# A change to a kernel

A Trainium2 kernel in Tile. Each change is traced through the code before it is run; then its result is given, and at the end why.

## The inputs

From the reference program:

~~~python
D_MODEL = 1024
BATCH = 1
SEQ = 512
DEPTH = 1
HEAD_DIM = 64
MOBA_HEADS = 8
MOBA_BLOCK = 256
MOBA_TOPK = 3
DSA_HEADS = 8
DSA_MAX_TOPK = 256
IDX_HEADS = 8
IDX_DIM = 64
N_GROUPS = 4
EXPERTS_PER_GROUP = 8
N_EXPERTS = N_GROUPS * EXPERTS_PER_GROUP
EXPERT_TOPK = 2
EXPERT_FF = 512
DISPATCH_BLOCK = 256
Q_CHUNK = 128
ROPE_THETA = 10000.0
RMS_EPS = 1e-6
NEG = -1e30
MOBA_WIDTH = MOBA_HEADS * HEAD_DIM
DSA_WIDTH = DSA_HEADS * HEAD_DIM
IDX_SCALE = (IDX_HEADS * IDX_DIM) ** -0.5
IN_SIZES = (MOBA_WIDTH,) * 3 + (DSA_WIDTH,) * 3 + (IDX_HEADS * IDX_DIM, IDX_DIM, IDX_HEADS, D_MODEL, D_MODEL)
IN_COLS = sum(IN_SIZES)
SPLIT_POINTS = tuple(int(v) for v in np.cumsum(IN_SIZES)[:-1])
kernel_name = "hybrid_moba_dsa_hier_moe_block"
_drawn_inputs = setup_inputs
def setup_inputs(seed: int = 0) -> dict:
    key = jax.random.key(seed)
    ks = jax.random.split(key, 16)
    nrm = jax.random.normal
    f32 = jnp.float32
    return {
        "x": nrm(ks[0], (BATCH, SEQ, D_MODEL), f32),
        "g_mix": 1.0 + 0.02 * nrm(ks[1], (DEPTH, D_MODEL), f32),
        "w_in": nrm(ks[2], (DEPTH, D_MODEL, IN_COLS), f32) * D_MODEL ** -0.5,
        "w_proj_a": nrm(ks[3], (DEPTH, MOBA_WIDTH, D_MODEL), f32) * MOBA_WIDTH ** -0.5,
        "w_proj_b": nrm(ks[4], (DEPTH, DSA_WIDTH, D_MODEL), f32) * DSA_WIDTH ** -0.5,
        "w_out": nrm(ks[5], (DEPTH, D_MODEL, D_MODEL), f32) * D_MODEL ** -0.5,
        "g_ffn": 1.0 + 0.02 * nrm(ks[6], (DEPTH, D_MODEL), f32),
        "w_group": nrm(ks[7], (DEPTH, D_MODEL, N_GROUPS), f32) * D_MODEL ** -0.5,
        "b_group": 0.01 * nrm(ks[8], (DEPTH, N_GROUPS), f32),
        "w_expert": nrm(ks[9], (DEPTH, D_MODEL, N_EXPERTS), f32) * D_MODEL ** -0.5,
        "b_expert": 0.01 * nrm(ks[10], (DEPTH, N_EXPERTS), f32),
        "w1": nrm(ks[11], (DEPTH, N_EXPERTS, D_MODEL, EXPERT_FF), f32) * D_MODEL ** -0.5,
        "w3": nrm(ks[12], (DEPTH, N_EXPERTS, D_MODEL, EXPERT_FF), f32) * D_MODEL ** -0.5,
        "w2": nrm(ks[13], (DEPTH, N_EXPERTS, EXPERT_FF, D_MODEL), f32) * EXPERT_FF ** -0.5,
        "g_final": 1.0 + 0.02 * nrm(ks[14], (D_MODEL,), f32),
    }
def setup_inputs(seed=0):
    import zlib
    import numpy as np
    out = dict(_drawn_inputs(seed))
    spreads = {}
    factors = {'g_mix': 2.706, 'b_group': 15.181, 'b_expert': 14.289, 'g_final': 8.255, 'g_ffn': 4.466}
    for name, (base, spread) in spreads.items():
        noise = np.random.default_rng([zlib.crc32(name.encode()), seed]).standard_normal(out[name].shape)
        drawn = base * np.exp(spread * noise) if base else spread * noise
        out[name] = __import__('jax').numpy.asarray(drawn.astype(out[name].dtype))
    for name, factor in factors.items():
        out[name] = (out[name] * factor).astype(out[name].dtype)
    return out
~~~

## The kernel

This version passes the check below. Parts that the changes do not touch are left out, as marked.

~~~python
import math
from contextlib import ExitStack
import numpy as np
import concourse.bass as bass
import concourse.tile as tile
from concourse import mybir
from concourse._compat import with_exitstack
F32 = mybir.dt.float32
F32R = mybir.dt.float32r
BF16 = mybir.dt.bfloat16
I32 = mybir.dt.int32
AF = mybir.ActivationFunctionType
ALU = mybir.AluOpType
AX = mybir.AxisListType
PSUM = bass.MemoryType.PSUM
P = 128
T = 512
D = 1024
NT = T // P
NK = D // P
DH = 64
NH = 8
TOPK = 128
NE = 32
NG = 4
EPG = 8
FF = 512
CAP = 64
CW = 256
EPS = 1e-6
NEG = -1e30
DROP = -3e38
BIGPOS = 1048576.0
IDX_SCALE = (8 * 64) ** -0.5
C_COLS = {}
def _const_block():
    parts = []
    def put(name, a):
        first = sum(p.shape[1] for p in parts)
        C_COLS[name] = (first, a.shape[1])
        parts.append(a.astype(np.float32))
# ... lines 42 to 49 left out
def _rope_block():
    inv = np.power(np.float32(10000.0), -np.arange(0, DH, 2, dtype=np.float32) / np.float32(DH))
    ang = np.arange(T, dtype=np.float32)[None, :] * inv.astype(np.float32)[:, None]
    cs = np.tile(np.cos(ang), (4, 1))
    sn = np.tile(np.sin(ang), (4, 1))
    mask = np.zeros((P, T), np.float32)
    mask[:, T - P:] = np.where(np.arange(P)[None, :] <= np.arange(P)[:, None], 0.0, NEG)
    return np.stack([cs, sn, mask], 1).astype(np.float32)
CONST = _const_block()
ROPE = _rope_block()
CHUNKS = ["qi0", "qi1", "va0", "va1", "qa0", "ka0", "qa1", "ka1", "vb0", "vb1", "qb0", "kb0", "qb1", "kb1",
          "ga0", "ga1", "ga2", "ga3", "gb0", "gb1", "gb2", "gb3"]
BASE = {"qa": 0, "ka": 512, "va": 1024, "qb": 1536, "kb": 2048, "vb": 2560, "qi": 3072, "ki": 3584, "wi": 3648,
        "ga": 3656, "gb": 4680}
def _chunk_cols(name):
    base, n = BASE[name[:2]], int(name[2:])
    if name[0] in "qk":
        heads = base + DH * (4 * n + np.arange(4))[:, None] + np.arange(DH // 2)[None, :]
        return np.concatenate([heads.reshape(-1), heads.reshape(-1) + DH // 2])
    return base + CW * n + np.arange(CW)
N_SLOTS = 14
N_MORE = 3
class Slots:
    def __init__(self):
        self.idle, self.held, self.count = [], {}, 0
    def add(self, pool, n, prefix):
        self.idle += [(pool, f"{prefix}{i}") for i in range(n)]
    def get(self, shape, dtype, name):
        assert self.idle, name
        assert math.prod(shape[1:]) <= 2048, (name, shape)
        place = self.idle.pop(0)
        self.count += 1
        t = place[0].tile(shape, dtype, tag=place[1], name=f"{name}_{self.count}")
        self.held[id(t)] = (place, t)
        return t
    def free(self, *tiles):
        for t in tiles:
            self.idle.append(self.held.pop(id(t))[0])
@with_exitstack
def layer_kernel(ctx: ExitStack, tc: tile.TileContext, xT, x, w_ki, w_ch, w_ab, w_out, g_mix, g_ffn, g_ffnk, g_fin, w_r, b_r,
                 w1, w3, w2, const, rope, out):
    nc = tc.nc
    pe, act, dve, pool, sp = nc.tensor, nc.scalar, nc.vector, nc.gpsimd, nc.sync
    cp = ctx.enter_context(tc.tile_pool(name="cp", bufs=1))
    sm = ctx.enter_context(tc.tile_pool(name="sm", bufs=3))
    big = ctx.enter_context(tc.tile_pool(name="big", bufs=1))
    pm = ctx.enter_context(tc.tile_pool(name="pm", bufs=3, space=PSUM))
    pa = ctx.enter_context(tc.tile_pool(name="pa", bufs=2, space=PSUM))
    pt_ = ctx.enter_context(tc.tile_pool(name="pt_", bufs=2, space=PSUM))
    pb = ctx.enter_context(tc.tile_pool(name="pb", bufs=1, space=PSUM))
    S = Slots()
    S.add(big, N_SLOTS, "s")
    temps = {"r": (ctx.enter_context(tc.tile_pool(name="t2r", bufs=1)), 8)}
    ring, mix = ExitStack(), ExitStack()
    rawp = ring.enter_context(tc.tile_pool(name="rawp", bufs=2, side="right"))
    wp = ring.enter_context(tc.tile_pool(name="wp", bufs=2, side="right"))
    c1 = mix.enter_context(tc.tile_pool(name="c1", bufs=1))
    t2p = mix.enter_context(tc.tile_pool(name="t2p", bufs=1))
    temps["e"], temps["p"] = (t2p, 3), (t2p, 4)
    def t2(shape, dtype=F32, name="t2", tag="r"):
        return temps[tag][0].tile(shape, dtype, tag=tag, name=name, bufs=temps[tag][1])
    def small(shape, name, dtype=F32):
        return sm.tile(shape, dtype, tag=name, name=name)
    def bank(name="mm"):
        return pm.tile([P, 512], F32, tag="mm", name=name)
    def split(hi, lo, raw, eng):
        act.copy(hi, raw)
        eng.tensor_tensor(lo, raw, hi.bitcast(F32), ALU.subtract)
    def load_split(src, cols=CW):
        hi, lo = [wp.tile([P, NK, cols], F32R, tag=n, name=n) for n in ("wh", "wl")]
        for a in range(0, NK, 4):
            raw = rawp.tile([P, 4, cols], F32, tag="raw", name="raw")
            sp.dma_start(out=raw, in_=src[:, a:a + 4])
            split(hi[:, a:a + 4], lo[:, a:a + 4], raw, pool if a else dve)
        return hi, lo
    def load_split_half(src):
        both = S.get([P, 2, 4, CW], F32R, "wab")
        raw = rawp.tile([P, 4, CW], F32, tag="raw", name="raw")
        sp.dma_start(out=raw, in_=src)
        split(both[:, 0], both[:, 1], raw, dve)
        return both
    xg = cp.tile([P, NK], F32, name="xg")
    sp.dma_start(out=xg, in_=g_mix)
# ... lines 133 to 138 left out
        sp.dma_start(out=r, in_=xT[:, k])
# ... lines 140 to 143 left out
    cb = cp.tile([P, CONST.shape[1]], F32, name="cb")
    sp.dma_start(out=cb, in_=const)
    def cst(name):
        a, n = C_COLS[name]
        return cb[:, a:a + n]
    ident, ones = cst("ident"), cst("ones")
    rc = c1.tile([P, 4, T], F32, name="rc")
    cosr, sinr, cmask, rbc = rc[:, 0], rc[:, 1], rc[:, 2], rc[:, 3]
    xtok = [S.get([P, 2, D], F32, "xtok") for _ in range(2)]
    ssq = cp.tile([P, NT], F32, name="ssq")
    rstd = cp.tile([P, NT], F32, name="rstd")
    half = cp.tile([P, NT], F32, name="half")
    dve.memset(half, -0.5)
    junk = S.get([P, 2, D], F32, "junk")
    for t in range(NT):
        xt = xtok[t // 2][:, t % 2]
        sp.dma_start(out=xt, in_=x[t * P:(t + 1) * P])
        act.activation(junk[:, t % 2], xt, AF.Square, accum_out=ssq[:, t:t + 1])
    sp.dma_start(out=rc[:, 0:3], in_=rope)
    dve.tensor_scalar(rstd, ssq, 1.0 / D, EPS, ALU.mult, ALU.add)
    pool.tensor_tensor(rstd, rstd, half, ALU.pow)
    def xk(k, part):
        return (xh if part == 0 else xl)[k // 4][:, k % 4]
    def proj_T(w, col, ps, rows=P):
        hi, lo = w
        for k in range(NK):
            a = hi[:, k, col:col + P]
            pe.matmul(ps, a, xk(k, 0), start=k == 0, stop=False)
            pe.matmul(ps, a, xk(k, 1), start=False, stop=False)
            pe.matmul(ps, lo[:, k, col:col + P], xk(k, 0), start=False, stop=k == NK - 1)
    def rope_apply(na, nb, r1, r2, lo_a, lo_b):
        rows = r1.shape[0]
        t = t2([rows, T], name="rt")
        dve.tensor_tensor(r1, na, cosr[lo_a:lo_a + rows], ALU.mult)
        dve.tensor_tensor(t, nb, sinr[lo_b:lo_b + rows], ALU.mult)
        dve.tensor_tensor(r1, r1, t, ALU.subtract)
        u = t2([rows, T], name="ru")
        dve.tensor_tensor(r2, na, sinr[lo_a:lo_a + rows], ALU.mult)
        dve.tensor_tensor(u, nb, cosr[lo_b:lo_b + rows], ALU.mult)
        dve.tensor_tensor(r2, r2, u, ALU.add)
    def split2(r):
        rows = r.shape[0]
        h = t2([rows, T], F32R, "rh")
        l = t2([rows, T], F32R, "rl")
        split(h, l, r, pool)
        return h, l
    def rope_split(pa_, pb_, rows=P, lo_b=0):
        r1, r2 = t2([rows, T], name="r1"), t2([rows, T], name="r2")
        rope_apply(pa_, pb_, r1, r2, 0, lo_b)
        return split2(r1) + split2(r2)
    def two_blocks(w):
        psa, psb = bank(), bank()
        proj_T(w, 0, psa)
        proj_T(w, P, psb)
        return psa, psb
    def q_quad(name, ps=None):
        psa, psb = ps or two_blocks(load_split(w_ch[CHUNKS.index(name)]))
        qs = S.get([P, 4, T], F32R, "q" + name)
        h1, l1, h2, l2 = rope_split(psa, psb)
        for j in range(4):
            src = slice(32 * j, 32 * j + 32)
            h0, l0 = (0, 64) if j % 2 == 0 else (64, 0)
            for a, r in ((h0, h1), (h0 + 32, h2), (l0, l1), (l0 + 32, l2)):
                move(qs[a:a + 32, j], r[src])
        return qs
    def k_quad(name, klo, ofs):
        psa, psb = two_blocks(load_split(w_ch[CHUNKS.index(name)]))
        ks = S.get([P, 4, T], F32R, "k" + name)
        h1, l1, h2, l2 = rope_split(psa, psb)
        for j in range(4):
            src = slice(32 * j, 32 * j + 32)
            for a, r in ((0, h1), (32, h2), (64, h1), (96, h2)):
                move(ks[a:a + 32, j], r[src])
            a = 64 * (j % 2)
            move(klo[a:a + 32, ofs + j // 2], l1[src])
            move(klo[a + 32:a + 64, ofs + j // 2], l2[src])
        return ks
    def v_proj(name):
# ... lines 222 to 233 left out
        return v
    def move(dst, src):
        sp.dma_start(out=dst.bitcast(F32), in_=src.bitcast(F32))
    kst = S.get([P, 4, T], F32R, "kst")
# ... lines 238 to 240 left out
    rps = pb.tile([P, 512], F32, tag="o", name="rps")
# ... lines 242 to 256 left out
    wi = c1.tile([P, NT, NH], F32, name="wi")
    tp = pt_.tile([P, 512], F32, tag="tr", name="tp")
# ... lines 259 to 263 left out
    for i in range(1, NT):
        bias_b[i] = c1.tile([P, (i + 1) * P], F32, name=f"bias{i}")
    def idx_scores(i):
        n = (i + 1) * P
        sc = bias_b[i]
        for h in range(NH):
            qs = qis[h // 4][:, h % 4, i * P:(i + 1) * P]
            a = 64 * (h % 2)
            ps = pa.tile([P, 512], F32, tag="sc", name="ips")
# ... lines 273 to 278 left out
    def topk_steps(i):
        sc = bias_b[i]
        for _ in range(TOPK // 8):
            m8 = small([P, 8], "m8")
            dve.max(m8, sc)
            dve.match_replace(sc, m8, sc, DROP)
            yield
        dve.tensor_scalar(sc, sc, DROP / 2, NEG, ALU.is_gt, ALU.mult)
# ... lines 287 to 289 left out
    def topk_all():
        for i in range(1, NT):
            yield from topk_steps(i)
            yield
    topk = topk_all()
    def side(gen, n):
        for _ in range(n):
            if next(gen, "end") == "end":
                return
    def attend(qs, ks, klo, kofs, v, h0, ops, bias_of, pr):
        for i in range(NT):
# ... lines 301 to 303 left out
            for s in range(2):
                j = 2 * pr + s
                a = 64 * s
                ps = pa.tile([P, 512], F32, tag="sc", name="ps")
# ... lines 308 to 316 left out
                tr = pt_.tile([P, 512], F32, tag="tr", name="tr")
# ... lines 318 to 327 left out
    def causal(i):
        return cmask[:, T - (i + 1) * P:]
    def sparse(i):
        return cmask[:, T - P:] if i == 0 else bias_b[i]
    def attend_quad(quad, v, bias_of, oh, ol):
        qs, ks, klo, kofs, n = quad
        for pr in range(2):
            ops = pb.tile([P, 512], F32, tag="o", name="ops")
            attend(qs, ks, klo, kofs, v, 4 * n, ops, bias_of, pr)
            act.copy(oh[:, 2 * n + pr], ops)
            dve.tensor_tensor(ol[:, 2 * n + pr], ops, oh[:, 2 * n + pr].bitcast(F32), ALU.subtract)
    def quads(name, n, klo):
        return (q_quad(f"q{name}{n}"), k_quad(f"k{name}{n}", klo, 2 * n), klo, 2 * n, n)
# ... lines 341 to 358 left out
    attend_quad(qd2, vb, sparse, *oT["b"])
    def branch(name, half, n):
        wg = load_split(w_ch[CHUNKS.index(f"g{name}{n}")])
        wo = load_split_half(w_ab[half, n])
# ... lines 363 to 383 left out
        for c, g, py in branch("a", 0, n):
# ... lines 385 to 389 left out
        for c, g, py in branch("b", 1, n):
# ... lines 391 to 397 left out
    more = ctx.enter_context(tc.tile_pool(name="more", bufs=1, reuse_waits="tile"))
    S.add(more, N_MORE, "m")
    gff = S.get([P, D], F32, "gff")
    sp.dma_start(out=gff, in_=g_ffn)
    wr = cp.tile([P, NK, NG + NE], F32, name="wr")
    br = cp.tile([P, NG + NE], F32, name="br")
    gfk = cp.tile([P, NK], F32, name="gfk")
    sp.dma_start(out=wr, in_=w_r)
    sp.dma_start(out=br, in_=b_r)
    sp.dma_start(out=gfk, in_=g_ffnk)
    for k in range(NK):
        dve.tensor_scalar(wr[:, k], wr[:, k], gfk[:, k:k + 1], None, ALU.mult)
    x2 = [S.get([P, 2, D], F32, "x2") for _ in range(2)]
    def x2t(t):
        return x2[t // 2][:, t % 2]
    for t in range(NT):
        sp.dma_start(out=x2t(t), in_=x[t * P:(t + 1) * P])
    def x2_chunk(n, w, t):
        hi, lo = w
        ps = bank()[:, :CW]
        sl = slice(t * P, (t + 1) * P)
        for k in range(NK):
            a = mh[k // 4][:, k % 4, sl]
            pe.matmul(ps, a, hi[:, k], start=k == 0, stop=False)
            pe.matmul(ps, a, lo[:, k], start=False, stop=False)
            pe.matmul(ps, ml[k // 4][:, k % 4, sl], hi[:, k], start=False, stop=k == NK - 1)
        o = x2t(t)[:, n * CW:(n + 1) * CW]
        dve.tensor_tensor(o, ps, o, ALU.add)
    def halves():
        for e in range(0, NE, 2):
            for m in range(3):
                for part in range(2):
                    for s in range(2):
                        yield e + s, m, part
    todo = list(halves())
    have = {}
    def fetch(n):
        for _ in range(n):
            if not todo or not S.idle:
                return
            e, m, part = todo.pop(0)
            t = S.get([P, 2048], F32, "we")
            src = (w1, w3, w2)[m][e].rearrange("(p k) f -> p (k f)", p=P)
            sp.dma_start(out=t, in_=src[:, part * 2048:(part + 1) * 2048])
            have[e, m, part] = t
    def spend(e, m, part):
        S.free(have.pop((e, m, part)))
        fetch(1)
    E = cp.tile([P, NT, NE], F32, name="E")
    G = cp.tile([P, NT, NE], F32, name="G")
    pos = cp.tile([P, NT, NE], F32, name="pos")
    ecum = cp.tile([P, NE], F32, name="ecum")
    rs2 = cp.tile([P, NT], F32, name="rs2")
    dve.memset(ecum, 0.0)
    iota = cst("iota")
    h2h = [S.get([P, 2, NK, P], F32R, "h2h") for _ in range(2)]
    h2l = [S.get([P, 2, NK, P], F32R, "h2l") for _ in range(2)]
    def first_max(v, n, tag):
        m = small([P, 1], "m" + tag)
        dve.tensor_reduce(m, v, AX.X, ALU.max)
        o = small([P, n], "o" + tag)
        dve.tensor_scalar(o, v, m, -1024.0, ALU.is_ge, ALU.mult)
        dve.tensor_tensor(o, o, iota[:, :n], ALU.add)
        f = small([P, 1], "f" + tag)
        dve.tensor_reduce(f, o, AX.X, ALU.min)
        dve.tensor_scalar(o, o, f, None, ALU.is_equal)
        return m, o
    def inv_rms(dst, src):
        s1 = small([P, 1], "ss")
        junk = t2([P, D], BF16, name="junk")
        act.activation(junk, src, AF.Square, accum_out=s1)
        dve.tensor_scalar(s1, s1, 1.0 / D, EPS, ALU.mult, ALU.add)
        pool.tensor_tensor(dst, s1, half[:, 0:1], ALU.pow)
    def route(t):
        xt = x2t(t)
        inv_rms(rs2[:, t:t + 1], xt)
        lps = pb.tile([P, 512], F32, tag="o", name="lps")
        for a in range(2):
            tr = pa.tile([P, 512], F32, tag="sc", name="xtr")
# ... lines 477 to 481 left out
            for k in range(4):
                pe.matmul(lps[:NG + NE, :P], wr[:, 4 * a + k], xs[:, k], start=a + k == 0, stop=a + k == 4)
        lt = t2([P, P], name="lt")
        dve.tensor_copy(lt[:NG + NE], lps[:NG + NE, :P])
        lq = pt_.tile([P, 512], F32, tag="tr", name="lq")
        pe.transpose(lq[:, :NG + NE], lt[:NG + NE], ident[:NG + NE, :NG + NE])
        lg = small([P, NG + NE], "lg")
        dve.scalar_tensor_tensor(lg, lq[:, :NG + NE], rs2[:, t:t + 1], br, ALU.mult, ALU.add)
        gm, g1 = first_max(lg[:, :NG], NG, "g")
        d4 = small([P, NG], "d4")
        gs = small([P, 1], "gs")
        dve.tensor_scalar(d4, lg[:, :NG], gm, None, ALU.subtract)
        act.activation(d4, d4, AF.Exp, accum_out=gs)
        dve.tensor_scalar(g1, g1, 1.0, -NEG, ALU.subtract, ALU.mult)
        el = small([P, NG, EPG], "el")
        dve.tensor_tensor(el, lg[:, NG:].rearrange("p (g e) -> p g e", g=NG),
                          g1.unsqueeze(2).to_broadcast([P, NG, EPG]), ALU.add)
        el = el.rearrange("p g e -> p (g e)")
        m1, o1 = first_max(el, NE, "e1")
        dve.scalar_tensor_tensor(el, o1, DROP, el, ALU.mult, ALU.add)
        m2, o2 = first_max(el, NE, "e2")
        e2 = small([P, 1], "e2")
        dve.tensor_tensor(e2, m2, m1, ALU.subtract)
        act.activation(e2, e2, AF.Exp)
        w1_, w2_ = small([P, 1], "w1_"), small([P, 1], "w2_")
        dve.scalar_tensor_tensor(w1_, e2, 1.0, gs, ALU.add, ALU.mult)
        dve.reciprocal(w1_, w1_)
        dve.tensor_tensor(w2_, w1_, e2, ALU.mult)
        dve.tensor_tensor(E[:, t], o1, o2, ALU.add)
        dve.tensor_scalar(G[:, t], o1, w1_, None, ALU.mult)
        dve.scalar_tensor_tensor(G[:, t], o2, w2_, G[:, t], ALU.mult, ALU.add)
        pps = pt_.tile([P, 512], F32, tag="tr", name="pps")
# ... lines 514 to 518 left out
        for a in range(2):
# ... lines 520 to 528 left out
    ordered = ExitStack()
    ordered.enter_context(tc.manual_schedule(engines={mybir.EngineType.SP}))
    ws = [load_split(w_out[n]) for n in range(2)]
    fetch(3)
# ... lines 533 to 537 left out
    ws = ws[2:]
# ... lines 539 to 547 left out
    t2m = ctx.enter_context(tc.tile_pool(name="t2m", bufs=1, side="right", reuse_waits="tile"))
    more2 = ctx.enter_context(tc.tile_pool(name="more2", bufs=1, side="right", reuse_waits="tile"))
    S.add(more2, N_MORE, "n")
    temps["m"] = (t2m, 6)
    cps = pt_.tile([P, 512], F32, tag="tr", name="cps")
    pe.matmul(cps[:, :NE], ones, ecum, start=True, stop=True)
    cmax = cp.tile([P, 1], F32, name="cmax")
    dve.tensor_reduce(cmax, cps[:, :NE], AX.X, ALU.max)
    cint = cp.tile([P, 1], I32, name="cint")
    dve.tensor_copy(cint, cmax)
    slot = cst("slot")
    def one_hot(dst, e, n, nt0, nt, shift=None):
        dve.tensor_tensor(dst, slot.unsqueeze(1).unsqueeze(1).to_broadcast([P, nt, n, CAP]),
                          pos[:, nt0:nt0 + nt, e:e + n].unsqueeze(3).to_broadcast([P, nt, n, CAP]), ALU.is_equal)
    def gather(sel, width):
        xs = S.get([P, NK, width], F32, "xs")
        per = 512 // width
        for a in range(NK // per):
            ps = bank("gps")
            for b in range(per):
                k = a * per + b
                for t in range(NT):
                    o = ps[:, b * width:(b + 1) * width]
                    pe.matmul(o, h2h[t // 2][:, t % 2, k], sel(t), start=t == 0, stop=False)
                    pe.matmul(o, h2l[t // 2][:, t % 2, k], sel(t), start=False, stop=t == NT - 1)
            act.copy(xs[:, a * per:(a + 1) * per], ps.rearrange("p (k s) -> p k s", k=per))
        return xs
    def pair_mlp(xs, first, gate, weights, spent, ne=2):
        rows = CAP * ne
        ps1, ps3 = pa.tile([P, 512], F32, tag="sc", name="h1"), pa.tile([P, 512], F32, tag="sc", name="h3")
        for m, ps in ((0, ps1), (1, ps3)):
            for part in range(2):
                for k in range(4):
                    for s in range(ne):
                        c = first + CAP * s
                        pe.matmul(ps[CAP * s:CAP * s + CAP], xs[:, 4 * part + k, c:c + CAP],
                                  weights(s, m, part)[:, k * FF:(k + 1) * FF], start=part + k == 0,
                                  stop=part + k == 4)
                for s in range(ne):
                    spent(s, m, part)
        a = t2([P, FF], name="silu", tag="m")
        act.activation(a[:rows], ps1[:rows], AF.Silu)
        dve.scalar_tensor_tensor(a[:rows], a[:rows], gate[:rows], ps3[:rows], ALU.mult, ALU.mult)
        tr = pt_.tile([P, 512], F32, tag="tr", name="htr")
        av = a.rearrange("s (p k) -> s p k", k=4)
        for k in range(4):
            pe.transpose(tr[:, k * rows:(k + 1) * rows], av[:rows, :, k], ident[:rows, :rows])
        hT = t2([P, 4, rows], name="hT", tag="m")
        act.copy(hT, tr[:, :4 * rows].rearrange("p (k s) -> p k s", k=4))
        ys = [bank("y0"), bank("y1")]
        for part in range(2):
            for k in range(2):
                for hf in range(2):
                    for s in range(ne):
                        c = k * D + hf * 512
                        pe.matmul(ys[hf][CAP * s:CAP * s + CAP], hT[:, 2 * part + k, CAP * s:CAP * s + CAP],
                                  weights(s, 2, part)[:, c:c + 512], start=part + k == 0, stop=part + k == 2)
            for s in range(ne):
                spent(s, 2, part)
        out_ = []
        for hf in range(2):
            yh, yl = t2([P, 512], F32R, name="yh"), t2([P, 512], F32R, name="yl")
            act.copy(yh[:rows], ys[hf][:rows])
            dve.tensor_tensor(yl[:rows], ys[hf][:rows], yh[:rows].bitcast(F32), ALU.subtract)
            out_.append((yh[:rows], yl[:rows]))
        return out_
    def combine(selT, y):
        rows = selT.shape[0]
        for t in range(NT):
            for hf in range(2):
                ps = bank("cps")
                sl = selT[:, t * P:(t + 1) * P]
                pe.matmul(ps, sl, y[hf][0], start=True, stop=False)
                pe.matmul(ps, sl, y[hf][1], start=False, stop=True)
                o = x2t(t)[:, hf * 512:(hf + 1) * 512]
                dve.tensor_tensor(o, ps, o, ALU.add)
    def transposed(gsel, width):
        tr = pt_.tile([P, 512], F32, tag="tr", name="gtr")
        for t in range(NT):
            pe.transpose(tr[:width, t * P:(t + 1) * P], gsel[:, t], ident)
        selT = t2([P, T], F32R, name="selT", tag="m")
        gate = small([P, 1], "gate")
        dve.tensor_scalar(selT[:width], tr[:width], 0.0, None, ALU.not_equal)
        dve.tensor_reduce(gate[:width], tr[:width], AX.X, ALU.max)
        return selT[:width], gate
    fetch(len(S.idle) - 1)
    for e in range(0, NE, 4):
        sel = [t2([P, 2, 4, CAP], F32R, name="sel") for _ in range(2)]
        for a in range(2):
            one_hot(sel[a], e, 4, 2 * a, 2)
        xs = gather(lambda t: sel[t // 2][:, t % 2].rearrange("p e s -> p (e s)"), 4 * CAP)
        for q in range(2):
            gsel = t2([P, NT, 2, CAP], name="gsel", tag="m")
            for a in range(2):
                dve.tensor_tensor(gsel[:, 2 * a:2 * a + 2], sel[a][:, :, 2 * q:2 * q + 2].bitcast(F32),
                                  G[:, 2 * a:2 * a + 2, e + 2 * q:e + 2 * q + 2].unsqueeze(3).to_broadcast([P, 2, 2, CAP]),
                                  ALU.mult)
            selT, gate = transposed(gsel.rearrange("p t e s -> p t (e s)"), P)
            e0 = e + 2 * q
            y = pair_mlp(xs, 2 * CAP * q, gate, lambda s, m, part: have[e0 + s, m, part],
                         lambda s, m, part: spend(e0 + s, m, part))
            combine(selT, y)
        S.free(xs)
    ordered.close()
    S.free(*[have.pop(k) for k in list(have)])
    rv = nc.values_load(cint[0:1, 0:1], min_val=0, max_val=T)
    with tc.If(rv > CAP):
        ecur = cp.tile([P, 1], F32, name="ecur")
        pe_, ge_ = cp.tile([P, NT], F32, name="pe_"), cp.tile([P, NT], F32, name="ge_")
        oh = cp.tile([P, NE], F32, name="oh")
        tmp = cp.tile([P, NT, NE], F32, name="tmp")
        dve.memset(ecur, 0.0)
        with tc.For_i(0, NE, 1) as ev:
# ... lines 661 to 668 left out
            for m in range(3):
                for part in range(2):
                    wt[m, part] = S.get([P, 2048], F32, "wf")
                    src = (w1, w3, w2)[m].rearrange("e (p k) f -> e p (k f)", p=P)
                    sp.dma_start(out=wt[m, part],
                                 in_=src[bass.ds(ev, 1), :, part * 2048:(part + 1) * 2048].rearrange("e p c -> p (e c)"))
            for r in range(1, T // CAP):
                dve.tensor_scalar(pe_, pe_, float(CAP), None, ALU.subtract)
                sel = t2([P, NT, CAP], F32R, name="fsel")
                dve.tensor_tensor(sel, slot.unsqueeze(1).to_broadcast([P, NT, CAP]),
                                  pe_.unsqueeze(2).to_broadcast([P, NT, CAP]), ALU.is_equal)
                xs = gather(lambda t: sel[:, t], CAP)
                gsel = t2([P, NT, CAP], name="fgsel")
                dve.tensor_tensor(gsel, sel.bitcast(F32), ge_.unsqueeze(2).to_broadcast([P, NT, CAP]), ALU.mult)
                selT, gate = transposed(gsel, CAP)
                y = pair_mlp(xs, 0, gate, lambda s, m, part: wt[m, part], lambda s, m, part: None, ne=1)
                combine(selT, y)
                S.free(xs)
            S.free(*wt.values())
    gfn = S.get([P, D], F32, "gfn")
    sp.dma_start(out=gfn, in_=g_fin)
    for t in range(NT):
        xt = x2t(t)
        r = small([P, 1], "fin")
        inv_rms(r, xt)
        for a in range(2):
            sl = slice(a * 512, (a + 1) * 512)
            o = t2([P, 512], name="fo")
            dve.scalar_tensor_tensor(o, xt[:, sl], r, gfn[:, sl], ALU.mult, ALU.mult)
            sp.dma_start(out=out[t * P:(t + 1) * P, sl], in_=o)
def host_layout(inputs):
    f = {k: np.asarray(v) for k, v in inputs.items()}
    w_in = f["w_in"][0]
    def pk(a, nk):
        return np.ascontiguousarray(a.reshape(nk, P, -1).transpose(1, 0, 2))
    ki = np.zeros((D, P), np.float32)
    ki[:, :DH + NH] = w_in[:, BASE["ki"]:BASE["ki"] + DH + NH]
    ab = np.stack([np.stack([pk(f[n][0][:, c * CW:(c + 1) * CW], 4) for c in range(4)]) for n in ("w_proj_a", "w_proj_b")])
    return {
        "xT": pk(f["x"][0].T, NK), "x": f["x"][0], "w_ki": pk(ki, NK),
        "w_ch": np.stack([pk(w_in[:, _chunk_cols(n)], NK) for n in CHUNKS]),
        "w_ab": ab, "w_out": np.stack([pk(f["w_out"][0][:, c * CW:(c + 1) * CW], NK) for c in range(4)]),
        "g_mix": np.ascontiguousarray(f["g_mix"][0].reshape(NK, P).T),
        "g_ffnk": np.ascontiguousarray(f["g_ffn"][0].reshape(NK, P).T),
        "g_ffn": np.broadcast_to(f["g_ffn"][0], (P, D)).copy(), "g_fin": np.broadcast_to(f["g_final"], (P, D)).copy(),
        "w_r": pk(np.concatenate([f["w_group"][0], f["w_expert"][0]], 1), NK),
        "b_r": np.broadcast_to(np.concatenate([f["b_group"][0], f["b_expert"][0]])[None], (P, 36)).copy(),
        "w1": f["w1"][0], "w3": f["w3"][0], "w2": f["w2"][0], "const": CONST, "rope": ROPE,
    }
ORDER = ["xT", "x", "w_ki", "w_ch", "w_ab", "w_out", "g_mix", "g_ffn", "g_ffnk", "g_fin", "w_r", "b_r", "w1", "w3", "w2", "const",
         "rope"]
def kernel(**inputs):
# ... lines 721 to 727 left out
    for name in ORDER:
        a = laid[name]
        arrays[f"in_{name}_dram"] = a
        args.append(nc.dram_tensor(f"in_{name}_dram", a.shape, _mybir.dt.from_np(a.dtype), kind="ExternalInput").ap())
    args.append(nc.dram_tensor("out_0_dram", (T, D), F32, kind="ExternalOutput").ap())
# ... lines 733 to 737 left out
~~~

## The check

Each version is built for the chip and then run in the instruction-level simulator with its race detector on. The run must end, and the outputs must be finite and agree with the reference within bounds. A version can fail by a data race, a semaphore race, a deadlock, NaN or inf, wrong values, a read of memory that it has not written, or a refusal by the build. The simulator fills memory that was never written with NaN and refuses most reads of bytes that still belong to an earlier tile. Tile gives a tile its slot at its first write; tiles of one tag take their slots in the order in which the code first writes them, while other ready work may be reordered; a deadlock over slots is found when the kernel is built.

## Change 1, to the kernel above

~~~diff
--- before.py
+++ after.py
@@ -9,6 +9,7 @@
 F32R = mybir.dt.float32r
 BF16 = mybir.dt.bfloat16
 I32 = mybir.dt.int32
+U32 = mybir.dt.uint32
 AF = mybir.ActivationFunctionType
 ALU = mybir.AluOpType
 AX = mybir.AxisListType
@@ -24,6 +25,7 @@
 NE = 32
 NG = 4
 EPG = 8
+NL = 40
 FF = 512
 CAP = 64
 CW = 256
@@ -99,13 +101,13 @@
     pb = ctx.enter_context(tc.tile_pool(name="pb", bufs=1, space=PSUM))
     S = Slots()
     S.add(big, N_SLOTS, "s")
-    temps = {"r": (ctx.enter_context(tc.tile_pool(name="t2r", bufs=1)), 8)}
     ring, mix = ExitStack(), ExitStack()
     rawp = ring.enter_context(tc.tile_pool(name="rawp", bufs=2, side="right"))
     wp = ring.enter_context(tc.tile_pool(name="wp", bufs=2, side="right"))
     c1 = mix.enter_context(tc.tile_pool(name="c1", bufs=1))
     t2p = mix.enter_context(tc.tile_pool(name="t2p", bufs=1))
-    temps["e"], temps["p"] = (t2p, 3), (t2p, 4)
+    t2r = ring.enter_context(tc.tile_pool(name="t2r", bufs=1, side="right"))
+    temps = {"r": (t2r, 8), "e": (t2p, 3), "p": (t2p, 4)}
     def t2(shape, dtype=F32, name="t2", tag="r"):
         return temps[tag][0].tile(shape, dtype, tag=tag, name=name, bufs=temps[tag][1])
     def small(shape, name, dtype=F32):
@@ -397,21 +399,24 @@
     mix.close()
     more = ctx.enter_context(tc.tile_pool(name="more", bufs=1, reuse_waits="tile"))
     S.add(more, N_MORE, "m")
-    gff = S.get([P, D], F32, "gff")
-    sp.dma_start(out=gff, in_=g_ffn)
-    wr = cp.tile([P, NK, NG + NE], F32, name="wr")
-    br = cp.tile([P, NG + NE], F32, name="br")
+    ordered = ExitStack()
+    ordered.enter_context(tc.manual_schedule(engines={mybir.EngineType.SP}))
+    ws = [load_split(w_out[n]) for n in range(2)]
+    x2 = [S.get([P, 2, D], F32, "x2") for _ in range(2)]
+    def x2t(t):
+        return x2[t // 2][:, t % 2]
+    for t in range(NT):
+        sp.dma_start(out=x2t(t), in_=x[t * P:(t + 1) * P])
+    wr = cp.tile([P, NK, NL], F32, name="wr")
+    br = cp.tile([P, NL], F32, name="br")
     gfk = cp.tile([P, NK], F32, name="gfk")
     sp.dma_start(out=wr, in_=w_r)
     sp.dma_start(out=br, in_=b_r)
     sp.dma_start(out=gfk, in_=g_ffnk)
     for k in range(NK):
         dve.tensor_scalar(wr[:, k], wr[:, k], gfk[:, k:k + 1], None, ALU.mult)
-    x2 = [S.get([P, 2, D], F32, "x2") for _ in range(2)]
-    def x2t(t):
-        return x2[t // 2][:, t % 2]
-    for t in range(NT):
-        sp.dma_start(out=x2t(t), in_=x[t * P:(t + 1) * P])
+    gff = S.get([P, D], F32, "gff")
+    sp.dma_start(out=gff, in_=g_ffn)
     def x2_chunk(n, w, t):
         hi, lo = w
         ps = bank()[:, :CW]
@@ -431,14 +436,20 @@
                         yield e + s, m, part
     todo = list(halves())
     have = {}
+    def load_half(dst, src, part, by_columns=False):
+        if by_columns:
+            src = src.rearrange("(p k) f -> p k f", p=P)[:, :, part * 512:(part + 1) * 512]
+            sp.dma_start(out=dst.rearrange("p (k f) -> p k f", k=4), in_=src)
+        else:
+            src = src.rearrange("(p k) f -> p (k f)", p=P)
+            sp.dma_start(out=dst, in_=src[:, part * 2048:(part + 1) * 2048])
     def fetch(n):
         for _ in range(n):
             if not todo or not S.idle:
                 return
             e, m, part = todo.pop(0)
             t = S.get([P, 2048], F32, "we")
-            src = (w1, w3, w2)[m][e].rearrange("(p k) f -> p (k f)", p=P)
-            sp.dma_start(out=t, in_=src[:, part * 2048:(part + 1) * 2048])
+            load_half(t, (w1, w3, w2)[m][e], part, m == 2 and e >= NE - 2)
             have[e, m, part] = t
     def spend(e, m, part):
         S.free(have.pop((e, m, part)))
@@ -452,16 +463,6 @@
     iota = cst("iota")
     h2h = [S.get([P, 2, NK, P], F32R, "h2h") for _ in range(2)]
     h2l = [S.get([P, 2, NK, P], F32R, "h2l") for _ in range(2)]
-    def first_max(v, n, tag):
-        m = small([P, 1], "m" + tag)
-        dve.tensor_reduce(m, v, AX.X, ALU.max)
-        o = small([P, n], "o" + tag)
-        dve.tensor_scalar(o, v, m, -1024.0, ALU.is_ge, ALU.mult)
-        dve.tensor_tensor(o, o, iota[:, :n], ALU.add)
-        f = small([P, 1], "f" + tag)
-        dve.tensor_reduce(f, o, AX.X, ALU.min)
-        dve.tensor_scalar(o, o, f, None, ALU.is_equal)
-        return m, o
     def inv_rms(dst, src):
         s1 = small([P, 1], "ss")
         junk = t2([P, D], BF16, name="junk")
@@ -480,42 +481,48 @@
             xs = t2([P, 4, P], name="xs")
             act.copy(xs, tr.rearrange("p (k q) -> p k q", k=4))
             for k in range(4):
-                pe.matmul(lps[:NG + NE, :P], wr[:, 4 * a + k], xs[:, k], start=a + k == 0, stop=a + k == 4)
+                pe.matmul(lps[:NL, :P], wr[:, 4 * a + k], xs[:, k], start=a + k == 0, stop=a + k == 4)
         lt = t2([P, P], name="lt")
-        dve.tensor_copy(lt[:NG + NE], lps[:NG + NE, :P])
+        dve.tensor_copy(lt[:NL], lps[:NL, :P])
         lq = pt_.tile([P, 512], F32, tag="tr", name="lq")
-        pe.transpose(lq[:, :NG + NE], lt[:NG + NE], ident[:NG + NE, :NG + NE])
-        lg = small([P, NG + NE], "lg")
-        dve.scalar_tensor_tensor(lg, lq[:, :NG + NE], rs2[:, t:t + 1], br, ALU.mult, ALU.add)
-        gm, g1 = first_max(lg[:, :NG], NG, "g")
-        d4 = small([P, NG], "d4")
-        gs = small([P, 1], "gs")
-        dve.tensor_scalar(d4, lg[:, :NG], gm, None, ALU.subtract)
-        act.activation(d4, d4, AF.Exp, accum_out=gs)
-        dve.tensor_scalar(g1, g1, 1.0, -NEG, ALU.subtract, ALU.mult)
+        pe.transpose(lq[:, :NL], lt[:NL], ident[:NL, :NL])
+        lg = small([P, NL], "lg")
+        dve.scalar_tensor_tensor(lg, lq[:, :NL], rs2[:, t:t + 1], br, ALU.mult, ALU.add)
+        gv, gi = small([P, 8], "gv"), small([P, 8], "gi", U32)
+        dve.max(gv, lg[:, :8])
+        dve.max_index(gi, gv, lg[:, :8])
+        pen = small([P, NG], "pen")
+        dve.tensor_scalar(pen, iota[:, :NG], gi[:, 0:1], NEG, ALU.not_equal, ALU.mult)
         el = small([P, NG, EPG], "el")
-        dve.tensor_tensor(el, lg[:, NG:].rearrange("p (g e) -> p g e", g=NG),
-                          g1.unsqueeze(2).to_broadcast([P, NG, EPG]), ALU.add)
+        dve.tensor_tensor(el, lg[:, 8:].rearrange("p (g e) -> p g e", g=NG),
+                          pen.unsqueeze(2).to_broadcast([P, NG, EPG]), ALU.add)
         el = el.rearrange("p g e -> p (g e)")
-        m1, o1 = first_max(el, NE, "e1")
-        dve.scalar_tensor_tensor(el, o1, DROP, el, ALU.mult, ALU.add)
-        m2, o2 = first_max(el, NE, "e2")
-        e2 = small([P, 1], "e2")
-        dve.tensor_tensor(e2, m2, m1, ALU.subtract)
-        act.activation(e2, e2, AF.Exp)
-        w1_, w2_ = small([P, 1], "w1_"), small([P, 1], "w2_")
-        dve.scalar_tensor_tensor(w1_, e2, 1.0, gs, ALU.add, ALU.mult)
-        dve.reciprocal(w1_, w1_)
-        dve.tensor_tensor(w2_, w1_, e2, ALU.mult)
-        dve.tensor_tensor(E[:, t], o1, o2, ALU.add)
-        dve.tensor_scalar(G[:, t], o1, w1_, None, ALU.mult)
-        dve.scalar_tensor_tensor(G[:, t], o2, w2_, G[:, t], ALU.mult, ALU.add)
+        ev_, ei = small([P, 8], "ev"), small([P, 8], "ei", U32)
+        dve.max(ev_, el)
+        dve.max_index(ei, ev_, el)
+        o1 = small([P, NE], "o1")
+        dve.tensor_scalar(o1, iota, ei[:, 0:1], None, ALU.is_equal)
+        dve.scalar_tensor_tensor(E[:, t], iota, ei[:, 1:2], o1, ALU.is_equal, ALU.add)
         pps = pt_.tile([P, 512], F32, tag="tr", name="pps")
         pe.matmul(pps[:, :NE], cst("tri"), E[:, t], start=True, stop=t == 0)
         if t > 0:
             pe.matmul(pps[:, :NE], ones, ecum, start=False, stop=True)
         dve.scalar_tensor_tensor(pos[:, t], E[:, t], -BIGPOS, pps[:, :NE], ALU.mult, ALU.add)
         dve.tensor_tensor(ecum, ecum, E[:, t], ALU.add)
+        d4, gs = small([P, NG], "d4"), small([P, 1], "gs")
+        dve.tensor_scalar(d4, lg[:, :NG], gv[:, 0:1], None, ALU.subtract)
+        act.activation(d4, d4, AF.Exp, accum_out=gs)
+        e2 = small([P, 1], "e2")
+        dve.tensor_tensor(e2, ev_[:, 1:2], ev_[:, 0:1], ALU.subtract)
+        act.activation(e2, e2, AF.Exp)
+        g1, g2 = small([P, 1], "g1"), small([P, 1], "g2")
+        dve.scalar_tensor_tensor(g1, e2, 1.0, gs, ALU.add, ALU.mult)
+        dve.reciprocal(g1, g1)
+        dve.tensor_tensor(g2, g1, e2, ALU.mult)
+        o2, ef = small([P, NE], "o2"), small([P, 1], "ef")
+        dve.tensor_copy(ef, ei[:, 1:2])
+        dve.tensor_scalar(o2, iota, ef, g2, ALU.is_equal, ALU.mult)
+        dve.scalar_tensor_tensor(G[:, t], o1, g1, o2, ALU.mult, ALU.add)
         for a in range(2):
             hn = t2([P, 512], name="hn")
             sl = slice(a * 512, (a + 1) * 512)
@@ -526,10 +533,7 @@
             lo = h2l[t // 2][:, t % 2, :, q].rearrange("p k q -> p q k")
             act.copy(ho, hv)
             dve.tensor_tensor(lo, hv, ho.bitcast(F32), ALU.subtract)
-    ordered = ExitStack()
-    ordered.enter_context(tc.manual_schedule(engines={mybir.EngineType.SP}))
-    ws = [load_split(w_out[n]) for n in range(2)]
-    fetch(3)
+    fetch(2)
     for n in range(2):
         for t in range(NT):
             x2_chunk(n, ws[n], t)
@@ -548,7 +552,10 @@
     t2m = ctx.enter_context(tc.tile_pool(name="t2m", bufs=1, side="right", reuse_waits="tile"))
     more2 = ctx.enter_context(tc.tile_pool(name="more2", bufs=1, side="right", reuse_waits="tile"))
     S.add(more2, N_MORE, "n")
-    temps["m"] = (t2m, 6)
+    temps.update({n: (t2m, b) for n, b in (("sel", 2), ("gsel", 1), ("selT", 2), ("silu", 1), ("hT", 1), ("yh", 2),
+                                           ("yl", 2))})
+    gfn = t2m.tile([P, D], F32, name="gfn")
+    sp.dma_start(out=gfn, in_=g_fin)
     cps = pt_.tile([P, 512], F32, tag="tr", name="cps")
     pe.matmul(cps[:, :NE], ones, ecum, start=True, stop=True)
     cmax = cp.tile([P, 1], F32, name="cmax")
@@ -556,23 +563,21 @@
     cint = cp.tile([P, 1], I32, name="cint")
     dve.tensor_copy(cint, cmax)
     slot = cst("slot")
-    def one_hot(dst, e, n, nt0, nt, shift=None):
+    def one_hot(dst, e, n, nt0, nt):
         dve.tensor_tensor(dst, slot.unsqueeze(1).unsqueeze(1).to_broadcast([P, nt, n, CAP]),
                           pos[:, nt0:nt0 + nt, e:e + n].unsqueeze(3).to_broadcast([P, nt, n, CAP]), ALU.is_equal)
-    def gather(sel, width):
-        xs = S.get([P, NK, width], F32, "xs")
+    def gather(xs, sel, width):
         per = 512 // width
         for a in range(NK // per):
             ps = bank("gps")
-            for b in range(per):
-                k = a * per + b
-                for t in range(NT):
+            for t in range(NT):
+                for b in range(per):
+                    k = a * per + b
                     o = ps[:, b * width:(b + 1) * width]
-                    pe.matmul(o, h2h[t // 2][:, t % 2, k], sel(t), start=t == 0, stop=False)
-                    pe.matmul(o, h2l[t // 2][:, t % 2, k], sel(t), start=False, stop=t == NT - 1)
+                    pe.matmul(o, h2h[t // 2][:, t % 2, k], sel(t), start=t + b == 0, stop=False, skip_group_check=True)
+                    pe.matmul(o, h2l[t // 2][:, t % 2, k], sel(t), start=False, stop=t == NT - 1, skip_group_check=True)
             act.copy(xs[:, a * per:(a + 1) * per], ps.rearrange("p (k s) -> p k s", k=per))
-        return xs
-    def pair_mlp(xs, first, gate, weights, spent, ne=2):
+    def mlp_up(xs, first, gate, weights, spent, ne=2):
         rows = CAP * ne
         ps1, ps3 = pa.tile([P, 512], F32, tag="sc", name="h1"), pa.tile([P, 512], F32, tag="sc", name="h3")
         for m, ps in ((0, ps1), (1, ps3)):
@@ -585,15 +590,22 @@
                                   stop=part + k == 4)
                 for s in range(ne):
                     spent(s, m, part)
-        a = t2([P, FF], name="silu", tag="m")
+        a = t2([P, FF], name="silu", tag="silu")
         act.activation(a[:rows], ps1[:rows], AF.Silu)
         dve.scalar_tensor_tensor(a[:rows], a[:rows], gate[:rows], ps3[:rows], ALU.mult, ALU.mult)
         tr = pt_.tile([P, 512], F32, tag="tr", name="htr")
         av = a.rearrange("s (p k) -> s p k", k=4)
         for k in range(4):
             pe.transpose(tr[:, k * rows:(k + 1) * rows], av[:rows, :, k], ident[:rows, :rows])
-        hT = t2([P, 4, rows], name="hT", tag="m")
+        hT = t2([P, 4, rows], name="hT", tag="hT")
         act.copy(hT, tr[:, :4 * rows].rearrange("p (k s) -> p k s", k=4))
+        return hT
+    def y_split(ps, rows):
+        yh, yl = t2([P, 512], F32R, name="yh", tag="yh"), t2([P, 512], F32R, name="yl", tag="yl")
+        split(yh[:rows], yl[:rows], ps[:rows], dve)
+        return yh[:rows], yl[:rows]
+    def mlp_down(hT, weights, spent, ne=2):
+        rows = CAP * ne
         ys = [bank("y0"), bank("y1")]
         for part in range(2):
             for k in range(2):
@@ -604,54 +616,25 @@
                                   weights(s, 2, part)[:, c:c + 512], start=part + k == 0, stop=part + k == 2)
             for s in range(ne):
                 spent(s, 2, part)
-        out_ = []
-        for hf in range(2):
-            yh, yl = t2([P, 512], F32R, name="yh"), t2([P, 512], F32R, name="yl")
-            act.copy(yh[:rows], ys[hf][:rows])
-            dve.tensor_tensor(yl[:rows], ys[hf][:rows], yh[:rows].bitcast(F32), ALU.subtract)
-            out_.append((yh[:rows], yl[:rows]))
-        return out_
-    def combine(selT, y):
-        rows = selT.shape[0]
+        return [y_split(ps, rows) for ps in ys]
+    def combine(selT, y, hf):
         for t in range(NT):
-            for hf in range(2):
-                ps = bank("cps")
-                sl = selT[:, t * P:(t + 1) * P]
-                pe.matmul(ps, sl, y[hf][0], start=True, stop=False)
-                pe.matmul(ps, sl, y[hf][1], start=False, stop=True)
-                o = x2t(t)[:, hf * 512:(hf + 1) * 512]
-                dve.tensor_tensor(o, ps, o, ALU.add)
+            ps = bank("cps")
+            sl = selT[:, t * P:(t + 1) * P]
+            pe.matmul(ps, sl, y[0], start=True, stop=False)
+            pe.matmul(ps, sl, y[1], start=False, stop=True)
+            o = x2t(t)[:, hf * 512:(hf + 1) * 512]
+            dve.tensor_tensor(o, ps, o, ALU.add)
     def transposed(gsel, width):
         tr = pt_.tile([P, 512], F32, tag="tr", name="gtr")
         for t in range(NT):
             pe.transpose(tr[:width, t * P:(t + 1) * P], gsel[:, t], ident)
-        selT = t2([P, T], F32R, name="selT", tag="m")
+        selT = t2([P, T], F32R, name="selT", tag="selT")
         gate = small([P, 1], "gate")
         dve.tensor_scalar(selT[:width], tr[:width], 0.0, None, ALU.not_equal)
         dve.tensor_reduce(gate[:width], tr[:width], AX.X, ALU.max)
         return selT[:width], gate
-    fetch(len(S.idle) - 1)
-    for e in range(0, NE, 4):
-        sel = [t2([P, 2, 4, CAP], F32R, name="sel") for _ in range(2)]
-        for a in range(2):
-            one_hot(sel[a], e, 4, 2 * a, 2)
-        xs = gather(lambda t: sel[t // 2][:, t % 2].rearrange("p e s -> p (e s)"), 4 * CAP)
-        for q in range(2):
-            gsel = t2([P, NT, 2, CAP], name="gsel", tag="m")
-            for a in range(2):
-                dve.tensor_tensor(gsel[:, 2 * a:2 * a + 2], sel[a][:, :, 2 * q:2 * q + 2].bitcast(F32),
-                                  G[:, 2 * a:2 * a + 2, e + 2 * q:e + 2 * q + 2].unsqueeze(3).to_broadcast([P, 2, 2, CAP]),
-                                  ALU.mult)
-            selT, gate = transposed(gsel.rearrange("p t e s -> p t (e s)"), P)
-            e0 = e + 2 * q
-            y = pair_mlp(xs, 2 * CAP * q, gate, lambda s, m, part: have[e0 + s, m, part],
-                         lambda s, m, part: spend(e0 + s, m, part))
-            combine(selT, y)
-        S.free(xs)
-    ordered.close()
-    S.free(*[have.pop(k) for k in list(have)])
-    rv = nc.values_load(cint[0:1, 0:1], min_val=0, max_val=T)
-    with tc.If(rv > CAP):
+    def rest_of_tokens():
         ecur = cp.tile([P, 1], F32, name="ecur")
         pe_, ge_ = cp.tile([P, NT], F32, name="pe_"), cp.tile([P, NT], F32, name="ge_")
         oh = cp.tile([P, NE], F32, name="oh")
@@ -666,36 +649,87 @@
             dve.tensor_reduce(ge_, tmp, AX.X, ALU.add)
             dve.tensor_scalar(ecur, ecur, 1.0, None, ALU.add)
             wt = {}
-            for m in range(3):
-                for part in range(2):
+            def weights(s, m, part):
+                if (m, part) not in wt:
                     wt[m, part] = S.get([P, 2048], F32, "wf")
                     src = (w1, w3, w2)[m].rearrange("e (p k) f -> e p (k f)", p=P)
-                    sp.dma_start(out=wt[m, part],
-                                 in_=src[bass.ds(ev, 1), :, part * 2048:(part + 1) * 2048].rearrange("e p c -> p (e c)"))
+                    sp.dma_start(out=wt[m, part], in_=src[bass.ds(ev, 1), :, part * 2048:(part + 1) * 2048].rearrange(
+                        "e p c -> p (e c)"))
+                return wt[m, part]
+            def spent(s, m, part):
+                S.free(wt.pop((m, part)))
             for r in range(1, T // CAP):
                 dve.tensor_scalar(pe_, pe_, float(CAP), None, ALU.subtract)
-                sel = t2([P, NT, CAP], F32R, name="fsel")
+                sel = t2([P, NT, CAP], F32R, name="fsel", tag="yl")
                 dve.tensor_tensor(sel, slot.unsqueeze(1).to_broadcast([P, NT, CAP]),
                                   pe_.unsqueeze(2).to_broadcast([P, NT, CAP]), ALU.is_equal)
-                xs = gather(lambda t: sel[:, t], CAP)
-                gsel = t2([P, NT, CAP], name="fgsel")
+                xs = t2([P, NK, CAP], name="fxs", tag="yh")
+                gather(xs, lambda t: sel[:, t], CAP)
+                gsel = t2([P, NT, CAP], name="fgsel", tag="gsel")
                 dve.tensor_tensor(gsel, sel.bitcast(F32), ge_.unsqueeze(2).to_broadcast([P, NT, CAP]), ALU.mult)
                 selT, gate = transposed(gsel, CAP)
-                y = pair_mlp(xs, 0, gate, lambda s, m, part: wt[m, part], lambda s, m, part: None, ne=1)
-                combine(selT, y)
-                S.free(xs)
-            S.free(*wt.values())
-    gfn = S.get([P, D], F32, "gfn")
-    sp.dma_start(out=gfn, in_=g_fin)
+                hT = mlp_up(xs, 0, gate, weights, spent, ne=1)
+                for hf, y in enumerate(mlp_down(hT, weights, spent, ne=1)):
+                    combine(selT, y, hf)
+    rv = None
+    fetch(len(S.idle) - 1)
+    xs = None
+    for pr in range(NE // 2):
+        e0, q = 2 * pr, pr % 2
+        def prepare(e):
+            sel = t2([P, NT, 4, CAP], F32R, name="sel", tag="sel")
+            for t in range(NT):
+                one_hot(sel[:, t:t + 1], e, 4, t, 1)
+            xs = S.get([P, NK, 4 * CAP], F32, "xs")
+            gather(xs, lambda t: sel[:, t].rearrange("p e s -> p (e s)"), 4 * CAP)
+            return sel, xs
+        if pr == 0:
+            sel, xs = prepare(0)
+        if pr == NE // 2 - 1:
+            ordered.close()
+            rv = nc.values_load(cint[0:1, 0:1], min_val=0, max_val=T)
+            with tc.If(rv > CAP):
+                rest_of_tokens()
+        gsel = t2([P, NT, 2, CAP], name="gsel", tag="gsel")
+        for a in range(2):
+            dve.tensor_tensor(gsel[:, 2 * a:2 * a + 2], sel[:, 2 * a:2 * a + 2, 2 * q:2 * q + 2].bitcast(F32),
+                              G[:, 2 * a:2 * a + 2, e0:e0 + 2].unsqueeze(3).to_broadcast([P, 2, 2, CAP]), ALU.mult)
+        selT, gate = transposed(gsel.rearrange("p t e s -> p t (e s)"), P)
+        def weights(s, m, part):
+            return have[e0 + s, m, part]
+        def spent(s, m, part):
+            spend(e0 + s, m, part)
+        hT = mlp_up(xs, 2 * CAP * q, gate, weights, spent)
+        if q == 1 and pr < NE // 2 - 1:
+            S.free(xs)
+            sel, xs = prepare(e0 + 2)
+        if pr < NE // 2 - 1:
+            for hf, y in enumerate(mlp_down(hT, weights, spent)):
+                combine(selT, y, hf)
+    part_sum = [[small([P, 1], f"ps{hf}{t}") for t in range(NT)] for hf in range(2)]
+    for hf in range(2):
+        ps = bank("y")
+        for k in range(4):
+            for s in range(2):
+                pe.matmul(ps[CAP * s:CAP * s + CAP], hT[:, k, CAP * s:CAP * s + CAP],
+                          weights(s, 2, hf)[:, k * 512:(k + 1) * 512], start=k == 0, stop=k == 3)
+        for s in range(2):
+            spent(s, 2, hf)
+        combine(selT, y_split(ps, P), hf)
+        for t in range(NT):
+            junk = t2([P, 512], name="junk", tag="gsel")
+            act.activation(junk, x2t(t)[:, hf * 512:(hf + 1) * 512], AF.Square, accum_out=part_sum[hf][t])
+            if hf == 0:
+                dve.tensor_scalar(part_sum[0][t], part_sum[0][t], 1.0 / D, EPS, ALU.mult, ALU.add)
     for t in range(NT):
-        xt = x2t(t)
         r = small([P, 1], "fin")
-        inv_rms(r, xt)
+        dve.scalar_tensor_tensor(r, part_sum[1][t], 1.0 / D, part_sum[0][t], ALU.mult, ALU.add)
+        pool.tensor_tensor(r, r, half[:, 0:1], ALU.pow)
+        o = t2([P, D], name="fo", tag="sel")
         for a in range(2):
             sl = slice(a * 512, (a + 1) * 512)
-            o = t2([P, 512], name="fo")
-            dve.scalar_tensor_tensor(o, xt[:, sl], r, gfn[:, sl], ALU.mult, ALU.mult)
-            sp.dma_start(out=out[t * P:(t + 1) * P, sl], in_=o)
+            dve.scalar_tensor_tensor(o[:, sl], x2t(t)[:, sl], r, gfn[:, sl], ALU.mult, ALU.mult)
+            sp.dma_start(out=out[t * P:(t + 1) * P, sl], in_=o[:, sl])
 def host_layout(inputs):
     f = {k: np.asarray(v) for k, v in inputs.items()}
     w_in = f["w_in"][0]
@@ -711,8 +745,9 @@
         "g_mix": np.ascontiguousarray(f["g_mix"][0].reshape(NK, P).T),
         "g_ffnk": np.ascontiguousarray(f["g_ffn"][0].reshape(NK, P).T),
         "g_ffn": np.broadcast_to(f["g_ffn"][0], (P, D)).copy(), "g_fin": np.broadcast_to(f["g_final"], (P, D)).copy(),
-        "w_r": pk(np.concatenate([f["w_group"][0], f["w_expert"][0]], 1), NK),
-        "b_r": np.broadcast_to(np.concatenate([f["b_group"][0], f["b_expert"][0]])[None], (P, 36)).copy(),
+        "w_r": pk(np.concatenate([f["w_group"][0], np.zeros((D, 4), np.float32), f["w_expert"][0]], 1), NK),
+        "b_r": np.broadcast_to(np.concatenate([f["b_group"][0], np.full(4, NEG, np.float32), f["b_expert"][0]]),
+                               (P, NL)).copy(),
         "w1": f["w1"][0], "w3": f["w3"][0], "w2": f["w2"][0], "const": CONST, "rope": ROPE,
     }
 ORDER = ["xT", "x", "w_ki", "w_ch", "w_ab", "w_out", "g_mix", "g_ffn", "g_ffnk", "g_fin", "w_r", "b_r", "w1", "w3", "w2", "const",
~~~

### Trace

1. The diff in its order.
   - `U32` and `NL = 40` are added.
   - `t2r` (8 x 2 KiB) moves from the left into `ring` on the right.
   - `ordered`, the first two `w_out` loads and the `x2` loads move up, and `gff` is loaded last. `wr` and `br` become 40 wide.
   - `load_half` reads w2 of the last two experts by columns.
   - `first_max` gives way to `dve.max`/`dve.max_index`. The first fetch drops from 3 to 2.
   - `t2m` gets its own tags plus `gfn`.
   - `gather` takes `xs`, puts t outside b, and has one start per bank.
   - `pair_mlp` splits into `mlp_up`, `y_split` and `mlp_down`.
   - The overflow branch becomes `rest_of_tokens`, called before the last pair.
   - The last down projection runs by output half, with the sums of squares taken in between. Host padding goes to 40 columns.

2. Space on the right. `rawp` is 2 x 4 KiB, `wp` is 4 x 8 KiB and `t2r` is 16 KiB, together 56 KiB. After `ring` closes, `t2m` holds sel 2 x 4, gsel 2, selT 2 x 2, silu 2, hT 2, yh 4, yl 4 and gfn 4, which is 30 KiB. With `more2` at 24 KiB that makes 54 KiB, inside the 56 that `ring` had. Earlier `t2r` stood on the left for the whole kernel, so the phases before the close have the same sum. `wr` and `br` grow by 144 bytes, and the `sm` tags by a few hundred bytes. The full total cannot be formed, because `_const_block` is partly left out.

3. Is tag "r" used after the close? The printed later calls of `t2` all name "sel", "gsel", "selT", "silu", "hT", "yh" or "yl". `inv_rms` is now called only by `route`. The place of `ring.close()` and of the route calls is in left-out lines that the diff does not touch, and so are the first lines of the For body.

4. Router padding. Host columns are group 0-3, zeros 4-7 and experts 8-39. `lps[:NL]` is 40 rows, and the transpose uses `ident[:40,:40]`. Logits 4-7 are 0 x rs2 + NEG = -1e30, finite. `dve.max` over 8 values sorts the four real ones first, so `gv[:, 0:1]` is the group maximum. The later equal values of -1e30 only affect indices 4-7, which nobody reads.

5. Index operands. `gi[:, 0:1]` is a uint32 pointer scalar beside the immediate NEG. The Trainium skill's page on DVE scalar operands says such a scalar is read at its own dtype and converted, that an immediate is fp32 regardless, and that two pointer scalars must share a dtype. The only place with two pointers is `tensor_scalar(o2, iota, ef, g2, ...)`, where `ef` is the fp32 copy. Is iota zero-based? The printed code does not settle that: `_const_block` is partly left out, and the old `first_max` worked for any base. Its name and use as expert index, with `ecur` starting at 0.0, fit base 0. `el` is penalised by -1e30 outside the chosen group, so the top two of `ev_` are in the group, and `E` and `G` follow as before.

6. `gather` start flags. Width 256 gives per = 2. t=0,b=0 has start=True, and the next writes to columns 0-255 accumulate. t=0,b=1 has start False onto columns 256-511. Is that adding to stale data? The Trainium skill's PSUM page says a `first_mm` matmul clears the bits of the whole 2 KiB bank over the quadrants written, and a later matmul without it overwrites where the bit is clear. M is 128, so all four quadrants are cleared and b=1 overwrites. At t=1 to 3 both add. Width 64 gives per = 8, where the same holds for b=1 to 7. No second start follows in that bank. Could b=1 be issued ahead of b=0? Both write one bank of one tile, where Tile keeps two TensorE instructions in queue order, so b=1 stays behind b=0.

7. Slots. 14 + 3 + 3 = 20. Two x2, two h2h and two h2l remain, which leaves 14 if `mh`, `ml` and `gff` are freed in the left-out lines. `fetch(len(S.idle) - 1)` leaves one slot for xs, giving 13 halves ahead. Each `spend` frees one and fetches one. At pr=1, `S.free(xs)` precedes `S.get` in `prepare(4)`, so a slot is there. `mlp_up` has already written its reads of the old xs, so the first gather write waits only on earlier work.

8. The last pair. At pr=15, 180 halves are spent and 192 fetched, so 12 are held, plus xs: 13, with one idle. `rest_of_tokens` gets one half at a time. `weights` allocates at the first k and `spent` frees after each (m, part), so the peak is one slot. The old six at once would not have fitted; this form does. Each of r = 1 to 7 reloads, since `wt.pop` empties the entry. ev gives the right expert each time.

9. Tags in that branch. fsel uses "yl" and fxs "yh", each 2 deep. Both are last read before `mlp_down` writes two yh and two yl, and those are read by `combine` before the next round. fxs is 8 x 64 x 4 = 2 KiB. The outer sel of e=28 (written at pr=13) keeps one of two "sel" buffers, and the branch writes none there. hT of pr=14 is already consumed, and hT of pr=15 comes after the branch.

10. SP order. With `ordered` opened earlier, SP follows program order: w_out, x2, wr, br, gfk, gff, fetches. Each waits only for work written earlier, such as the branch reads of `wp`. No DMA waits on a later one. `ordered.close()` comes before the If, and at pr=15 `todo` is empty, so no further fetch exists.

11. w2 by columns. `src[:, :, part*512:...]` is [128, 4, 512] into a [128, 2048] slot. Contraction index is p*4+k, matching `av` "s (p k)" and `hT[:, k]`. The final loop uses `weights(s, 2, hf)[:, k*512:...]` with start at k=0 and stop at k=3. e >= 30 is exactly the last pair, and `e0` is 30 there. Pairs s=0 and s=1 write partitions 0-63 and 64-127, which are different quadrants.

12. Final norm. `part_sum[0][t]` becomes sum/D + EPS, and `r` adds the second sum/D, then pow -0.5. `x2t` columns of half hf are finished by `combine(..., hf)` before the Square, and no later step changes half 0. junk takes "gsel" after its last read. `fo` [P, D] is 4 KiB in "sel", whose last reads are over, and four tiles rotate over two buffers. `gfn` was loaded at the opening of `t2m`.

13. Weighing. No printed line gives a fault. The riskiest new access is the unstarted write of gather's second block, closed by `start=t + b == 0` clearing the whole bank. Next is the slot count at the overflow branch, closed by `S.free(wt.pop((m, part)))` given the 14 slots, and the left-out freeing lines are the residual doubt. The forecast is a pass.

Verdict before the run: it passes the check (chance of passing: 80 in 100).

### Result

The version passed the check.

## Why change 1 passed

A near version deadlocked:

~~~text
DeadlockException: Deadlock detected!
Tile fsel_7491 (needed by I-7465, BassTileConditionalBlock from kernel.py::691) is waiting for a slot of tag 'sel' of pool 't2m' (bufs=2); only 1 of that tag's slots is held (by sel_7170), but this control-flow block can't start until as many are free as its body uses.
If the tiles on a line above must be live at the same time, raise bufs= for their tag or give some of them another tag.
  line 768, in kernel: with _tile.TileContext(nc, schedule_with_timeline_sim=True) as tc:
~~~

From that version to this one:

~~~diff
--- before.py
+++ after.py
@@ -661,5 +661,5 @@
             for r in range(1, T // CAP):
                 dve.tensor_scalar(pe_, pe_, float(CAP), None, ALU.subtract)
-                sel = t2([P, NT, CAP], F32R, name="fsel", tag="sel")
+                sel = t2([P, NT, CAP], F32R, name="fsel", tag="yl")
                 dve.tensor_tensor(sel, slot.unsqueeze(1).to_broadcast([P, NT, CAP]),
                                   pe_.unsqueeze(2).to_broadcast([P, NT, CAP]), ALU.is_equal)
~~~

The easiest place to break was the token-overflow branch. It runs before the last pair, yet `sel` made by `prepare(28)` at pr=13 is read after it: at pr=15 q is 1 and `gsel` reads `sel[:, 2 * a:2 * a + 2, 2 * q:2 * q + 2]`. That tile therefore holds one of the two slots of tag "sel" across `with tc.If(rv > CAP)`. The passing version writes `name="fsel", tag="yl"`. At entry both "yl" slots can be free, because pair 14's `combine` calls are written earlier and the next outer `y_split` comes later. Each round reads `fsel` before `mlp_down` writes its two `yl` tiles.

The near version had `tag="sel"` on that line. Its build stopped with `fsel_7491` waiting for tag 'sel' (bufs=2) while `sel_7170` held one slot. The deciding rule, as the message puts it for tag 'sel', is that this control-flow block can't start until as many of that tag's slots are free as its body uses. The body evidently counts as using two, since one was free and was not enough. `sel_7170` is likely the `prepare(28)` tile; the message does not say so. `gather`'s single start per bank is the other risk. It rests on the PSUM page's bank-wide clearing, and `start=t + b == 0` gives it.

The trace in hindsight. The forecast was right. Step 9 decided it: it has the e=28 `sel` keeping one of two buffers and the branch writing none there. It did not state the rule that a block needs its slots free at entry, which the near version's message supplies. The recounts hold: 30 + 24 = 54 KiB against 56, 192 - 180 = 12 halves, and 14 - 12 - 1 = 1 idle slot. Steps 2, 3, 5 and 7 rested partly on left-out lines: the space total, the place of the close, iota's base and the freeing of `mh`, `ml` and `gff`. The pass settles these doubts for the build and simulator; a chip run is not run.

To carry over. When a conditional block is moved between a tile's write and its last read, check for each tag that the body writes whether the slots it uses are free at block entry, counting the tiles that stay live across the block.
